# A change to a kernel

A Trainium2 kernel in raw Bass. Each change is traced through the code before it is run; then its result is given, and at the end why.

## The inputs

From the reference program:

~~~python
D_MODEL = 2048
BATCH = 1
SEQ = 256
DEPTH = 2
CHUNK = 64
N_META = 16
N_MIXERS = 2
N_S5_LAYERS = (DEPTH + 1) // 2
N_ATT_LAYERS = DEPTH // 2
EPS = 1e-6
S5_WIDTH = D_MODEL // 2
S5_GROUP = 16
S5_GROUPS = S5_WIDTH // S5_GROUP
S5_STATE = 64
DT_MIN = 1e-3
DT_MAX = 1e-1
HEAD_DIM = 64
N_HEADS = D_MODEL // HEAD_DIM
N_KV = N_HEADS // 8
GQA = N_HEADS // N_KV
Q_WIDTH = N_HEADS * HEAD_DIM
KV_WIDTH = N_KV * HEAD_DIM
WINDOW = 128
WINDOW_CHUNKS = WINDOW // CHUNK
REL_BUCKETS = 32
REL_MAX_DIST = 128
D_FF = 4 * D_MODEL
kernel_name = "hybrid_s5_swa_sink_streaming_trunk"
~~~

The reference program's inputs, by name, type and shape:

~~~text
x: float32 [1, 256, 2048]
meta_tokens: float32 [16, 2048]
norm_mix_gain: float32 [2, 2048]
norm_mlp_gain: float32 [2, 2048]
s5_w_in: float32 [1, 2048, 1024]
s5_log_dt: float32 [1, 64]
s5_a_re: float32 [1, 64, 64]
s5_a_im: float32 [1, 64, 64]
s5_b_re: float32 [1, 64, 64, 16]
s5_b_im: float32 [1, 64, 64, 16]
s5_c_re: float32 [1, 64, 16, 64]
s5_c_im: float32 [1, 64, 16, 64]
s5_d: float32 [1, 1024]
s5_w_glu: float32 [1, 1024, 1024]
s5_b_glu: float32 [1, 1024]
s5_w_out: float32 [1, 1024, 2048]
attn_w_qkv: float32 [1, 2048, 2560]
attn_q_gain: float32 [1, 64]
attn_k_gain: float32 [1, 64]
attn_sinks: float32 [1, 32]
attn_w_o: float32 [1, 2048, 2048]
rel_bias_table: float32 [32, 32]
mlp_w1: float32 [2, 2048, 8192]
mlp_w2: float32 [2, 8192, 2048]
~~~

## The kernel

This version passes the check below. Parts that the changes do not touch are left out, as marked.

~~~python
import math
from contextlib import ExitStack
import numpy as np
import concourse.bass as bass
from concourse import mybir
F32, F32R, I32 = mybir.dt.float32, mybir.dt.float32r, mybir.dt.int32
ACT, ALU, AX = mybir.ActivationFunctionType, mybir.AluOpType, mybir.AxisListType
D, NMETA, SEQ = 2048, 16, 256
L = NMETA + SEQ
KT = D // 128
EPS = 1e-6
WIDTH, GROUPS, GCH, STATE = D // 2, 64, 16, 64
CT = WIDTH // 128
PAIRS = GROUPS // 2
CHUNKS = L // 2
HD, NH, NKV = 64, 32, 4
CHUNK, NC = 64, SEQ // 64
HEADS = NH // NKV
KEYS = 2 * CHUNK + NMETA
MH = NMETA // 2
WIN = slice(MH, MH + 2 * CHUNK)
BLOCK = CHUNK + NMETA
RING = 4
N_IN = 16
H_GLU, H_OUT, H_MLP0 = 0, 8, 24
H_QKV = H_MLP0 + 256
H_WO = H_QKV + 40
H_MLP1 = H_WO + 32
H_END = H_MLP1 + 256
G_GLU, G_OUT, G_MLP0 = 0, 2, 6
G_QKV = G_MLP0 + 48
G_WO = G_QKV + 5
G_MLP1 = G_WO + 4
WO_ORDER = [(g, j) for g in (0, 1) for j in range(6)] + [(g, j) for g in (0, 1) for j in (6, 7)] \
    + [(g, j) for g in (2, 3) for j in range(8)]
W2_ORDER = [(0, 0), (0, 1), (1, 0), (1, 1), (0, 2), (0, 3), (1, 2), (1, 3)] + [(g, j) for g in (2, 3) for j in range(4)]
W2_BANK = [4, 6, 0, 2]
ENDS = ({7: 0, 15: 1, 19: 2, 23: 3, 27: 4, 31: 5},
        {7: 0, 15: 1, **{16 + k: 2 + g for k, (g, j) in enumerate(W2_ORDER) if j == 3}})
WO_ENDS = {WO_ORDER.index((g, 7)): g for g in range(4)}
WO_BANK = [0, 4, 0, 2]
BIAS_AFTER = (9, 12, 17, 20, 24, 28)
MAGIC = 12582912.0
MAGIC12 = MAGIC / 4096
V_GAIN, V_D, V_BGLU, V_QG, V_KG, NVEC = 0, 64, 72, 80, 81, 82
REL0 = L - 1
NREL = REL0 + CHUNK
NEG = -1.0e30
def shape_constants():
    p = np.arange(128)
    c = np.zeros((128, 6, 128), np.float32)
    c[:, 0] = np.eye(128)
    c[:, 1] = 1.0
    c[:, 2] = (p[:, None] // 64 == p[None] // 64) / 64.0
    c[:, 3] = p[:, None] // 64 == (p[None] // 16) % 2
    c[:, 4] = p[:, None] // 32 == p[None] // 32
    c[:, 5, 0:17] = 8 * np.arange(17)
# ... lines 58 to 63 stand in the diff
    far = np.minimum(8 + (far * np.float32(8)).astype(np.int32), 15)
    bucket = np.where(rel > 0, 16, 0) + np.where(n < 8, n, far)
    onehot = (np.arange(32)[:, None] == bucket[None]).astype(np.float32)
    return c.reshape(128, 768), np.ascontiguousarray(onehot)
def trunk(nc, x, meta, g_mix, g_mlp, w_in, log_dt, a_re, a_im, b_re, b_im, c_re, c_im, d_skip,
          w_glu, b_glu, w_out, w_qkv, q_gain, k_gain, sinks, w_o, rel_table, w1, w2,
          consts, onehot, out):
    ctx = ExitStack()
    sems = {}
    def sem(name):
        if name not in sems:
            sems[name] = ctx.enter_context(nc.semaphore(name))
        return sems[name]
    def sb(name, shape, dt=F32):
        return ctx.enter_context(nc.sbuf_tensor(name, shape, dt))
    def at(offset, name, shape, dt=F32):
        with ExitStack() as st:
            if offset:
                st.enter_context(nc.sbuf_tensor(f"below_{name}", [128, offset // 4], F32))
            return st.enter_context(nc.sbuf_tensor(name, shape, dt))
    BY_CHUNK = [[1, 2], [2, CHUNKS]]
    BOTH = [[0, 2], [1, 4 * CHUNKS]]
    META_ENDS = [[KEYS, 4], [MH + 2 * CHUNK, 2], [1, MH]]
    def twice(table, i):
        return view(table[:, 4 * i:4 * i + 4, :], BOTH)
    def by_pair(t):
        if not isinstance(t, bass.AP):
            t = t[:, :, :]
        return t.rearrange("p k (a c) -> p k a c", a=4)
    def view(ap, dims):
        return bass.AP(ap.tensor, ap.offset, [list(ap.ap[0])] + [list(d) for d in dims])
    with ctx:
        h = sb("h", [128, KT, L])
        raw = sb("raw", [128, RING, 2, 512])
        cst = sb("cst", [128, 6, 128])
        vecs = sb("vecs", [128, NVEC])
        hbglu = sb("hbglu", [128, 8])
        sinkb = sb("sinkb", [128, NH])
        var = sb("var", [128, L])
        rs0 = sb("rs0", [128, L])
        rstd = sb("rstd", [128, L])
        phase = sb("phase", [128, 4])
        ssqc = sb("ssqc", [128, 6])
        roots = sb("roots", [128, 4, 3])
        acc = ctx.enter_context(nc.psum_tensor("acc", [128, 8, 512], F32))
# ... lines 109 to 114 stand in the diff
        hg_hi = at(HG, "hg_hi", [128, KT, L], F32R)
        hg_lo = at(HG + 17408, "hg_lo", [128, KT, L], F32R)
        a_hi = at(A0, "a_hi", [128, CT, L], F32R)
        a_lo = at(A0 + 8704, "a_lo", [128, CT, L], F32R)
        rbuf = at(AR, "rbuf", [128, 4, L])
        asq = at(AR + 4352, "asq", [128, 4, L])
        sqb = at(AR + 8704, "sqb", [128, 4, L])
        ssq = at(AR + 13056, "ssq", [128, 4, L])
        hg = at(HG, "hg", [128, KT, L])
        wb = at(HG + 17408, "wb", [128, CT, 2, 2, 128])
        gt = at(HG + 17408, "gt", [128, CT, 2, L], F32R)
        g_hi, g_lo = gt[:, :, 0, :], gt[:, :, 1, :]
        u = at(A0, "u", [128, CT, L])
        rot = at(A0 + 8704, "rot", [128, 2, 4 * CHUNKS])
        angs = at(AR + 69760, "angs", [128, PAIRS, 25])
        ms2 = at(A0 + 11904, "ms2", [128, D // 8])
        angr = at(AR + 61568, "angr", [128, PAIRS, 25])
        ca = at(AR, "ca", [128, 2, 2, CT, 128])
        craw = at(AR, "craw", [128, 2, 4, 128])
        braw = at(AR + 16384, "braw", [PAIRS, 2, 2 * STATE * GCH])
        bp = at(AR + 16384, "bp", [128, 2, 2, PAIRS * 32])
        zc = [at(AR + 16384 + 4352 * k, f"zc{k}", [128, 2, 4 * CHUNKS]) for k in range(2)]
        zs = [at(AR + 25088, "zs0", [128, 2, 4 * CHUNKS]), at(AR + 32768, "zs1", [128, 2, 4 * CHUNKS])]
        tb = at(AR + 29440, "tb", [128, 2, CHUNKS])
        thb = at(AR + 30528, "thb", [128, 2, CHUNKS])
        ghb = at(AR + 31616, "ghb", [128, 2, CHUNKS])
        btmp = at(AR + 32768, "btmp", [128, 2, PAIRS, GCH])
        z = [at(A0 + 13056, "z0", [128, 2, 4 * CHUNKS]), at(AR + 37120, "z1", [128, 2, 4 * CHUNKS])]
        dssq = at(AR + 37120, "dssq", [128, 3, 128])
        biast = at(AR + 38656, "biast", [NH, NREL])
        oh = at(AR + 40000, "oh", [32, NREL])
        tbl = at(AR + 41344, "tbl", [32, NH])
        decay = [at(AR + 41472 + 2176 * k, f"decay{k}", [128, 4 * CHUNKS]) for k in range(2)]
        prow = at(AR + 41472, "prow", [PAIRS, 3, 128])
        dtrow = at(AR + 43008, "dtrow", [PAIRS, 2])
        kd = at(AR + 45824, "kd", [128, 2, CT, 128])
        warm = at(AR + 45824, "warm", [128, 128])
        prm = at(AR + 54016, "prm", [128, 27, PAIRS])
        cc = at(AR + 57472, "cc", [128, 2, PAIRS, GCH])
        cw = [at(AR + 61568 + 4096 * k, f"cw{k}", [128, 2, PAIRS, GCH]) for k in range(2)]
        bc = [at(AR + 73856 + 4096 * k, f"bc{k}", [128, 2, PAIRS, GCH]) for k in range(2)]
        vrow = at(AR + 84368, "vrow", [NVEC, 128])
        cosb = at(WS - 2048, "cosb", [128, PAIRS, CHUNKS])
        sinb = at(WS - 2048 + 17408, "sinb", [128, PAIRS, CHUNKS])
        xs = at(HG + 17408, "xs", [128, 2, D])
        ms = at(A0, "ms", [NMETA, D])
        s_sb = [at(AR + 4608 * k, f"s_sb{k}", [128, HEADS, KEYS]) for k in range(2)]
        e_sb = [at(AR + 9216 + 4608 * k, f"e_sb{k}", [128, HEADS, KEYS]) for k in range(2)]
        bias_w = at(AR + 18432, "bias_w", [128, NH, 128])
        bias_m = at(AR + 34816, "bias_m", [128, 2, NH, NMETA])
        qn = at(AR + 38912, "qn", [128, 4, SEQ])
        kk = at(AR + 43008, "kk", [128, NKV, (NC + 1) * BLOCK + NMETA])
        qmean = at(AR + 49664, "qmean", [128, SEQ])
        nsink = at(AR + 51200, "nsink", [128, NH])
        pnw = at(AR + 53760, "pnw", [128, HEADS, 128])
        pnm = at(AR + 57856, "pnm", [128, HEADS, NMETA])
        ptw = at(AR + 58368, "ptw", [128, HEADS, 128])
        ptm = at(AR + 62464, "ptm", [128, 128])
        small = at(AR + 62976, "small", [128, 18, HEADS])
        qsq = at(AR + 63552, "qsq", [128, 4, SEQ])
        o_sb = at(AR + 67648, "o_sb", [128, KT, SEQ])
        vpad = at(AR + 67648, "vpad", [128, 2, NMETA + CHUNK + SEQ])
        vmd = at(AR + 70336, "vmd", [128, 2, HEADS, NMETA])
        ksq = at(AR, "ksq", [128, 2, L])
# ... lines 179 to 185 stand in the diff
        hg3 = at(AR + 17408, "hg3", [128, 2, KT, L], F32R)
        hg3_hi, hg3_lo = hg3[:, 0, :, :], hg3[:, 1, :, :]
        gained = [(hg_hi, hg_lo)] * 3 + [(hg3_hi, hg3_lo)]
        def y_of(i):
            return acc[:, 6 + i % 2, 0:L].rearrange("p (r c) -> p r c", r=2)
        out_rows = at(HG, "out_rows", [128, 2, D])
        bias_dram = nc.dram_tensor("bias_by_distance", (NH, NREL), F32, kind="Internal").ap()
        s_raw = [sem(f"raw_landed{k}") for k in range(RING)]
        block = ctx.enter_context(nc.Block())
        def half(h0, i):
            return h0 if i is None else h0 + 32 * i
        def load_half(sp, h0, i, src):
            if h0 >= RING:
                sp.wait_ge(sem("lo_split"), half(h0 - RING + 1, i))
            else:
                sp.wait_ge(sem("in_used"), N_IN - RING + h0 + 1)
            sp.dma_start(raw[:, h0 % RING, :, :], src).then_inc(s_raw[h0 % RING], 16)
        def split_hi(act, h0, i=None):
            k = h0 % RING
            n = 16 * ((N_IN + h0) // RING + 1)
            act.wait_ge(s_raw[k], n if i is None else n + 16 * (32 // RING) * i)
            if h0 >= RING:
                act.wait_ge(sem("half_used"), half(h0 - RING + 1, i))
            nc.scalar.activation(whi[:, k, :, :], raw[:, k, :, :], ACT.Copy).then_inc(sem("hi_split"), 1)
        def split_lo(dve, h0, i=None):
            k = h0 % RING
            dve.wait_ge(sem("hi_split"), half(h0 + 1, i))
            nc.vector.tensor_tensor(wlo[:, k, :, :], raw[:, k, :, :], whi[:, k, :, :],
                                    ALU.subtract).then_inc(sem("lo_split"), 1)
        def mm_half(pe, h0, i, bset, xh, xl, kt, cols, first, last, packed=False, midway=None):
            pe.wait_ge(sem("lo_split"), half(h0 + 1, i))
            k, n_tok = h0 % RING, cols.stop - cols.start
            for n in range(4):
                if n == 2 and midway:
                    midway()
                for t in range(2):
                    for j, (w, xx) in enumerate(((whi, xh), (whi, xl), (wlo, xh))):
                        o = acc[:, bset + n // 2, SEQ * (n % 2):SEQ * (n % 2 + 1)] if packed \
                            else acc[:, 4 * bset + n, 0:n_tok]
                        m = nc.tensor.matmul(o, w[:, k, t, 128 * n:128 * n + 128], xx[:, kt + t, cols],
                                             start=first and t == 0 and j == 0 and not (packed and n % 2),
                                             stop=last and t == 1 and j == 2, skip_group_check=packed)
            m.then_inc(sem("half_used"), 1)
        ALLT, REAL = slice(0, L), slice(NMETA, L)
        def mm_group(pe, h0, i, g0, gi, xh, xl, halves, cols, ready=None):
            if g0 >= 2:
                pe.wait_ge(sem("group_out"), g0 - 1 if gi is None else g0 - 1 + 6 * gi)
            for j in range(halves):
                if ready:
                    ready(j)
                mm_half(pe, h0 + j, i, g0 % 2, xh, xl, 2 * j, cols, j == 0, j == halves - 1)
# ... lines 237 to 290 left out
        def mlp_pe(pe, H, G, layer, c, cols):
            h0, g0 = H + 32 * c, G + 6 * c
            atok = slice(0, cols.stop - cols.start)
# ... lines 294 to 309 left out
        def mm_wide(pe, h0, bset, kt, first, last):
            pe.wait_ge(sem("lo_split"), h0 + 1)
            k = h0 % RING
            for n in range(4):
                for t in range(2):
                    cols = slice(128 * n, 128 * n + 128)
                    nc.tensor.matmul(acc[:, 4 * bset + n, :], whi[:, k, t, cols], hg3[:, :, kt + t, REAL],
                                     start=first and t == 0, stop=False, skip_group_check=True)
                    m = nc.tensor.matmul(acc[:, 4 * bset + n, 0:SEQ], wlo[:, k, t, cols], hg3_hi[:, kt + t, REAL],
                                         start=False, stop=last and t == 1, skip_group_check=True)
            m.then_inc(sem("half_used"), 1)
        def mlp1_pe(pe, c):
# ... lines 322 to 335 left out
            for kk_, (g, j) in enumerate(W2_ORDER):
# ... lines 337 to 339 left out
                if j == 0 and c == 0:
                    for tb in range(2):
                        for t in range(4):
                            nc.tensor.matmul(acc[:, bank + tb, 128 * t:128 * t + 128],
                                             h[:, 4 * g + t, NMETA + 128 * tb:NMETA + 128 * tb + 128], ident,
                                             start=t == 0, stop=False, skip_group_check=True)
# ... lines 346 to 349 left out
                for t in range(2):
                    for tb in range(2):
                        rows = slice(128 * tb, 128 * tb + 128)
                        for n, (xx, w) in enumerate(((a_hi, whi), (a_lo, whi), (a_hi, wlo))):
                            m = nc.tensor.matmul(acc[:, bank + tb, :], xx[:, 2 * j + t, rows], w[:, k, t, :],
                                                 start=c > 0 and j == 0 and t == 0 and n == 0,
                                                 stop=j == 3 and t == 1 and n == 2, skip_group_check=True)
                m.then_inc(sem("half_used"), 1)
        def mlp_dve(dve, H, G, layer, c, i, cols, last_chunk):
# ... lines 359 to 367 left out
            for j in range(32):
                ends = ENDS[layer].get(j)
                if ends is not None:
# ... lines 371 to 374 left out
                    if ends < 2:
# ... lines 376 to 383 left out
                        nc.vector.scalar_tensor_tensor(
                            out=rbuf[:, :, 0:n], in0=src, scalar=0.0,
                            in1=view(rstd[:, cols], [[0, 4], [1, n]]),
# ... lines 387 to 405 left out
        def bias_load(eng, k):
# ... lines 407 to 411 left out
            else:
                pr, par = (k - 2) // 2, k % 2
                first = REL0 - NMETA - CHUNK * (2 * pr + par + 1) + 1
                eng.dma_start(bias_m[64 * par:64 * par + 64, pr, :, :],
# ... lines 416 to 450 left out
        ANGLE_PART = [slice(0, 8), slice(8, PAIRS)]
# ... lines 452 to 459 left out
        def _(sp):
# ... lines 461 to 489 left out
            def stream(h0, w, n_groups, halves, col0=0):
                for g in range(n_groups):
                    for j in range(halves):
                        src = w[256 * j:256 * j + 256, col0 + 512 * g:col0 + 512 * g + 512]
                        load_half(sp, h0 + halves * g + j, None, src.rearrange("(t p) n -> p t n", p=128))
# ... lines 495 to 518 left out
        def _(pe):
# ... lines 520 to 609 left out
            pe.wait_ge(sem("steps_landed"), 16)
# ... lines 611 to 631 left out
            for tb in range(2):
                nc.tensor.matmul(acc[:, 4, NMETA + 128 * tb:NMETA + 128 * tb + 128], ones, dssq[:, tb, :],
                                 start=True, stop=True, skip_group_check=True)
            nc.tensor.matmul(acc[:, 4, 0:NMETA], ones[0:NMETA, :], dssq[0:NMETA, 2, 0:NMETA], start=True, stop=True,
                             skip_group_check=True).then_inc(sem("stat_ready"), 1)
# ... lines 637 to 639 left out
            def responses(power, tiles, last=False):
# ... lines 641 to 646 left out
                for i in tiles:
                    o = acc[:, power, 64 * i:64 * i + 64]
                    for part in range(2):
                        m = nc.tensor.matmul(o, bp[:, power, part, 128 * i:128 * i + 128],
                                             cc[:, part, 4 * i:4 * i + 4, :],
                                             start=part == 0 and i == 0, stop=part == 1,
                                             skip_group_check=True)
                if last:
                    m.then_inc(sem("kd_tr"), 1)
            def s5_in(i):
# ... lines 657 to 661 left out
                for part in range(2):
                    for r in range(2):
                        for a in range(4):
                            rows = slice(32 * a, 32 * a + 32)
                            m = nc.tensor.matmul(acc[:, 2 + a, CHUNKS * part:CHUNKS * (part + 1)],
                                                 wb[rows, i, 1 - r, part, :], u[rows, i, r::2],
                                                 start=part == 0 and r == 0, stop=r == 1,
                                                 skip_group_check=True)
                m.then_inc(sem("v_ready"), 1)
            def s5_out(i):
# ... lines 672 to 678 left out
                for r, power, s in ((0, 0, 0), (1, 1, 0), (1, 0, 1)):
                    nc.tensor.matmul(acc[:, bank, CHUNKS * r:CHUNKS * (r + 1)], kd[:, power, i, :],
                                     u[:, i, s::2], start=r == 0, stop=False, skip_group_check=True)
# ... lines 682 to 685 left out
                for r in range(2):
                    for part, zz, k in ((0, zc, 0), (1, zc, 1), (1, zs, 0), (0, zs, 1)):
                        for a in range(4):
                            m = nc.tensor.matmul(
                                acc[32 * a:32 * a + 32, bank, CHUNKS * r + 1:CHUNKS * (r + 1)],
                                ca[:, r, part, i, 32 * a:32 * a + 32], zz[i % 2][:, k, CHUNKS * a:CHUNKS * (a + 1) - 1],
                                start=False, stop=zz is zs and k == 1, skip_group_check=True)
# ... lines 693 to 750 left out
            def q_stat(n):
# ... lines 752 to 754 left out
                for t in range(4):
                    m = nc.tensor.matmul(acc[32 * t:32 * t + 32, 2, 0:SEQ], block64[:, 0::4], qsq[:, t, :],
                                         start=True, stop=True, skip_group_check=True)
                m.then_inc(sem("q_stat"), 1)
            def q_turn(n):
                pe.wait_ge(sem("q_mean"), n + 1)
                for pr in range(2):
                    m = tr(acc[:, 2, SEQ + 128 * pr:SEQ + 128 * pr + 128], qmean[:, 128 * pr:128 * pr + 128], ident)
                m.then_inc(sem("q_turned"), 1)
            def scores(s):
                n, pr = s // 2, s % 2
                if s == 0:
                    pe.wait_ge(sem("kk_landed"), 64)
                else:
                    pe.wait_ge(sem("s_read"), s)
                if s and s % 2 == 0:
                    pe.wait_ge(sem("o_out"), s)
                for t in range(4):
                    for par in range(2):
                        rows = slice(64 * par, 64 * par + 64)
                        bank, col = (4 + par, KEYS * t) if t < 3 else (6 + par, 2 * KEYS)
                        for cp in range(2):
                            c = 2 * pr + cp
                            keys = kk[rows, n, BLOCK * c:BLOCK * c + 2 * (BLOCK + MH)]
                            m = nc.tensor.matmul(
                                acc[64 * cp:64 * cp + 64, bank, col:col + KEYS].rearrange("p (b k) -> p b k", b=2),
                                qn[rows, t, CHUNK * c:CHUNK * c + CHUNK],
                                keys.rearrange("p (b k) -> p b k", b=2)[:, :, 0:KEYS // 2],
                                start=True, stop=True, skip_group_check=True)
                m.then_inc(sem("s_ready"), 1)
            def turn_probs(s):
                pe.wait_ge(sem("p_ready"), s + 1)
                pe.wait_ge(sem("p_high_ready"), s + 1)
                if s % 2 == 0:
                    pe.wait_ge(sem("s_read"), s + 2)
                if s:
                    pe.wait_ge(sem("pt_ready"), s)
                for hh in range(HEADS):
                    tr(acc[:, 2 + hh // 4, 128 * (hh % 4):128 * (hh % 4) + 128], pnw[:, hh, :], ident)
                tr(acc[:, 6, 0:128], pnm[:, :, :].rearrange("p a b -> p (a b)"),
                   ident).then_inc(sem("t_ready"), 1)
            def values(s):
                n, pr = s // 2, s % 2
                pe.wait_ge(sem("pt_ready"), s + 1)
                if s:
                    pe.wait_ge(sem("o_out"), s)
                halves = [slice(64 * par, 64 * par + 64) for par in range(2)]
                for cp in range(2):
                    for par in range(2):
                        o = acc[halves[par], 7, :].rearrange("p (t c q) -> p t c q", t=4, c=2)[:, :, cp, :]
                        nc.tensor.matmul(o, vw[:, 2 * pr + cp, n, :],
# ... lines 806 to 814 stand in the diff
                    q_turn(n)
                    scores(2 * n)
                if j == 2:
                    scores(2 * n + 1)
                if j == 4:
                    turn_probs(2 * n)
                if j == 5:
                    values(2 * n)
                if j == 6:
                    turn_probs(2 * n + 1)
                if j == 7 and n == NKV - 1:
                    values(2 * n + 1)
            for g in range(5):
                if g == 1:
                    pe.wait_ge(sem("var_ready"), 2)
                if g >= 3:
                    values(2 * (g - 3) + 1)
                if g == 1:
                    pe.wait_ge(sem("group_out"), G_QKV)
                if g >= 3:
                    pe.wait_ge(sem("group_out"), G_QKV + g)
                if g == 2:
                    pe.wait_ge(sem("kv_read"), 1)
                def ready(j):
                    if g == 0 and j % 2 == 0:
                        pe.wait_ge(sem("hg_ready"), 4 + j // 2 + 1)
                    if g == 0 and j == 6:
                        pe.wait_ge(sem("group_out"), G_QKV)
                        norm_pe(pe, 2, STAT_BANK[2], ALLT)
                    if g == 1 and j == 1:
                        kv_stats()
                if g == 0:
                    mm_group(pe, H_QKV, None, G_QKV, None, hg_hi, hg_lo, 8, ALLT, ready)
                    continue
                for j in range(8):
                    ready(j)
                    midway = None
                    if j == 0 and g > 2:
                        midway = lambda: q_stat(g - 2)
                    if j == 1 and g == 2:
                        midway = lambda: attend(0, 0)
                    mm_half(pe, H_QKV + 8 * g + j, None, 4 if g == 1 else 0, hg_hi, hg_lo, 2 * j, REAL, j == 0, j == 7, True,
                            midway)
                    if g == 2 and j == 0:
                        q_stat(0)
                    elif g >= 2:
                        attend(g - 2, j)
            values(5)
            for k, (g, j) in enumerate(WO_ORDER):
                if j == 0:
                    if g == 0:
                        pe.wait_ge(sem("group_out"), G_WO)
                    if g == 1:
                        pe.wait_ge(sem("s_read"), 8)
                    if g == 2:
                        pe.wait_ge(sem("group_out"), G_WO + 1)
                if k == 0:
                    pe.wait_ge(sem("o_first"), 1)
                elif g == 0 and (j == 1 or j % 2 == 0):
                    pe.wait_ge(sem("o_ready"), j // 2 + 1)
                mm_half(pe, H_WO + k, None, WO_BANK[g], o_hi, o_lo, 2 * j, slice(0, SEQ), j == 0, j == 7, True,
                        (lambda: q_stat(3)) if k == 0 else None)
                if k < 8:
                    attend(3, k)
            for c in range(8):
                mlp1_pe(pe, c)
        @block.scalar
# ... lines 882 to 888 stand in the diff
            def x_unit(n):
                act.wait_ge(sem("x_tr"), n + 1)
                b = 2 + 2 * (n % 2)
                for t in range(2):
                    op = nc.scalar.activation(hg[:, 2 * n + t, :], acc[:, b + t, 0:L], ACT.Copy,
                                              scale=vecs[:, 2 * n + t:2 * n + t + 1])
                op.then_inc(sem("hg0_ready"), 1)
                nc.scalar.activation(h[:, 2 * n:2 * n + 2, :], acc[:, b:b + 2, 0:L], ACT.Copy).then_inc(sem("x_out"), 1)
            def turns(src, dst_half, dst_full, ready, done):
                act.wait_ge(sem(ready), 1)
                nc.scalar.activation(dst_full, src, ACT.Sin, scale=SIN_FULL)
                nc.scalar.activation(dst_half, src, ACT.Sin, scale=SIN_FULL / 2).then_inc(sem(done), 1)
            def spread(dst, src, ready, n, done):
                act.wait_ge(sem(ready), n)
                for g in range(2):
                    ps = slice(64 * g, 64 * g + 64)
                    op = nc.scalar.activation(dst[ps, :, :].rearrange("p k (q g c) -> p k q g c", g=2, c=GCH)[:, :, :, g, :],
                                              src[ps, :, :, :], ACT.Copy)
                op.then_inc(sem(done), 1)
            x_unit(0)
            x_unit(1)
            turns(P(F1), P(SH), P(SN), "turn_ready", "turn_sines")
            def squares(part):
                act.wait_ge(sem("sums_zero"), 1)
                for b in range(2):
                    cols = slice(1024 * part, 1024 * part + 1024)
                    op = nc.scalar.activation(xs[:, b, cols], xs[:, b, cols], ACT.Square,
                                              accum_out=ssqc[:, 2 * part + b:2 * part + b + 1])
                return op
            x_unit(2)
            x_unit(3)
            act.wait_ge(sem("start_tr"), 1)
            nc.scalar.activation(vecs[:, KT:], acc[:, 6, KT:NVEC], ACT.Copy).then_inc(sem("start_out"), 1)
            act.wait_ge(sem("start_tr"), 2)
            nc.scalar.activation(biast[:, :], acc[0:NH, 7, 0:NREL], ACT.Copy).then_inc(sem("start_out"), 1)
            squares(0)
            act.dma_start(cst[:, 2, :], consts[:, 256:384]).then_inc(sem("cst_landed"), 16)
            act.wait_ge(sem("ms2_landed"), 16)
            nc.scalar.activation(ms2[:, :], ms2[:, :], ACT.Square, accum_out=ssqc[:, 4:5])
            for n in range(4, 8):
                x_unit(n)
            squares(1).then_inc(sem("ssqc_ready"), 1)
            for part in range(2):
                act.wait_ge(sem("c_tr"), part + 1)
                nc.scalar.activation(cc[:, part, :, :], acc[:, 4 + part, :].rearrange("p (q c) -> p q c", c=GCH),
                                     ACT.Copy, scale=(1.0, -1.0)[part]).then_inc(sem("cc_out"), 1)
            act.wait_ge(sem("bp_zero"), 1)
            spread(bp[:, 0, :, :], bc[0], "bc_ready", 1, "bp_ready")
            act.wait_ge(sem("bp_zero"), 2)
# ... lines 938 to 943 left out
            def decays(i):
# ... lines 945 to 950 left out
                for a in range(4):
                    op = nc.scalar.activation(decay[i % 2][:, CHUNKS * a + 1:CHUNKS * (a + 1)], view(ones[:, 0:1], [[0, CHUNKS - 1]]), ACT.Copy,
# ... lines 953 to 969 left out
            def responses_out():
                act.wait_ge(sem("kd_tr"), 1)
                act.wait_ge(sem("steps_landed"), 16)
                for g in range(2):
                    for q in range(4):
                        op = nc.scalar.activation(kd[:, :, :, 32 * q + 16 * g:32 * q + 16 * g + 16],
                                                  acc[:, 0:2, :].rearrange("p k (i q c) -> p k i q c", i=CT, c=GCH)[:, :, :, q, :],
                                                  ACT.Copy, scale=mask8[:, 2 * q + g:2 * q + g + 1])
# ... lines 978 to 992 left out
            for i in range(CT):
# ... lines 994 to 1007 left out
                nc.scalar.activation(view(g_hi[:, i, :], BY_CHUNK), ghb[:, :, :], ACT.Copy, scale=0.5).then_inc(sem("g_hi_ready"), 1)
# ... lines 1009 to 1043 left out
            def exps(s):
# ... lines 1045 to 1049 left out
                for half_ in range(2):
                    act.wait_ge(sem("max_ready"), 2 * s + half_ + 1)
                    hs = slice(4 * half_, 4 * half_ + 4)
# ... lines 1053 to 1056 left out
            def turned(s):
# ... lines 1058 to 1060 left out
                nc.scalar.activation(ptm[:, :].rearrange("p (c q) -> p c q", q=CHUNK)[:, :, ::-1],
# ... lines 1062 to 1068 left out
            def out_hi(n):
# ... lines 1070 to 1073 left out
                rows = (slice(None), slice(4 * n if n else 2, 4 * n + 4))
                nc.scalar.activation(o_hi[rows], o_sb[rows], ACT.Copy).then_inc(sem("o_hi_ready"), 1)
# ... lines 1076 to 1121 left out
        def _(pool):
            tt = nc.gpsimd.tensor_tensor
            rows = [(V_GAIN + 16 * k, (g_mix, g_mlp)[k % 2][k // 2].rearrange("(a b) -> a b", b=128)) for k in (1, 2, 3)]
            rows += [(V_D, d_skip[0].rearrange("(a b) -> a b", b=128)),
                     (V_BGLU, b_glu[0].rearrange("(a b) -> a b", b=128))]
            for r0, src in rows:
# ... lines 1128 to 1161 left out
            for n in range(NKV):
# ... lines 1163 to 1165 left out
            for s in range(8):
# ... lines 1167 to 1171 left out
                tt(pnw[:, 0:4, :], e[:, :, WIN], view(rd, [[1, 4], [0, 128]]), ALU.mult)
                tt(pnm[:, 0:4, :].rearrange("p h (b k) -> p h b k", b=2), view(e, META_ENDS), view(rd, [[1, 4], [0, 2], [0, MH]]),
                   ALU.mult).then_inc(sem("p_ready"), 1)
        @block.vector
        def _(dve):
# ... lines 1177 to 1186 left out
            v.tensor_copy(prow[:, 2, :].rearrange("q (g p) -> q g p", g=2),
                          view(dtrow[:, :], [[1, 2], [0, STATE]])).then_inc(sem("dt_spread"), 1)
# ... lines 1189 to 1221 left out
            def params_2():
# ... lines 1223 to 1225 left out
                n_ = view(steps, [[0, PAIRS], [1, 25]])
                dve.wait_ge(sem("turn_ready"), 1)
                dve.wait_ge(sem("steps_landed"), 16)
# ... lines 1229 to 1246 left out
                a = step(tt(angs[:, :, :], view(P(FH), wide), n_, ALU.mult))
# ... lines 1248 to 1258 left out
                a = step(tt(angr[:, :, :], view(P(FL), wide), n_, ALU.mult))
# ... lines 1260 to 1305 left out
            def scale(dst, src, swapped, re, im, sign, done):
                f_re = view(P(re), [[0, 2], [1, PAIRS], [0, GCH]])
                f_im = view(P(im - 1), [[PAIRS, 2], [1, PAIRS], [0, GCH]]) if sign < 0 \
                    else view(P(im), [[-PAIRS, 2], [1, PAIRS], [0, GCH]])
# ... lines 1310 to 1312 left out
            def angle_sums(k):
                q = ANGLE_PART[k]
                n = q.stop - q.start
                tt(cosb[:, q, :].rearrange("p q (a b) -> p q a b", b=8),
                   view(angs[:, q, :], [[25, n], [1, 17], [0, 8]]),
                   view(angs[:, q, 17:18], [[25, n], [0, 17], [1, 8]]), ALU.add).then_inc(sem("angle_sum"), 1)
# ... lines 1319 to 1322 left out
            def u_out(i):
# ... lines 1324 to 1326 left out
                tt(u[:, i:i + n, :], acc[:, b:b + n, 0:L], view(rstd[:, :], [[0, n], [1, L]]),
# ... lines 1328 to 1352 left out
            scale(bc[0], acc[:, 6:8, :].rearrange("p k (c q) -> p k q c", c=GCH),
                  view(acc[:, 7, :], [[-512, 2], [1, PAIRS], [PAIRS, GCH]]), FRE, FIM, -1, "bc_ready")
# ... lines 1355 to 1372 left out
            link(stt(out=vecs[:, V_KG:V_KG + 1], in0=vecs[:, V_QG:V_QG + 1], scalar=HD ** -0.5,
                     in1=vecs[:, V_KG:V_KG + 1], op0=ALU.mult, op1=ALU.mult))
            dve.wait_ge(sem("cos_ready"), 1)
            def rotate_in(i):
                zz = z[i % 2]
                vin = view(acc[:, 2:6, 0:2 * CHUNKS], [[CHUNKS, 2], [512, 4], [1, CHUNKS]])
# ... lines 1379 to 1423 left out
            def s5_low(i):
                dve.wait_ge(sem("g_hi_ready"), i + 1)
                stt(out=view(g_lo[:, i, :], BY_CHUNK), in0=ghb[:, :, :], scalar=0.5, in1=view(g_hi[:, i, :], BY_CHUNK),
# ... lines 1427 to 1454 left out
            for j in range(8):
                if j % 4 == 3:
# ... lines 1457 to 1461 left out
                    for q in range(2):
                        part = slice(2 * q, 2 * q + 2)
# ... lines 1464 to 1466 left out
                    for q in range(2):
                        dve.wait_ge(sem("z_hi_ready"), 2 * g + q + 1)
                        tiles = slice(4 * g + 2 * q, 4 * g + 2 * q + 2)
# ... lines 1470 to 1490 left out
            def q_root(n):
                dve.wait_ge(sem("q_turned"), n + 1)
                var_q, root, t = small[:, 14:16, :], small[:, 12:14, :], small[:, 16:18, :]
                v.tensor_copy(var_q, acc[:, 2, SEQ:].rearrange("p (c h x) -> p c h x", c=2, h=HEADS)[:, :, :, 0]
# ... lines 1495 to 1500 left out
            def read_scores(s, half_):
                p, root = s_sb[s % 2], small[:, 12 + s % 2, :]
                if half_ == 0:
# ... lines 1504 to 1506 left out
                    link(tt(p[:, 0:4, :].rearrange("p (t b) k -> p b t k", b=2),
                            acc[:, 4:6, 0:2 * KEYS].rearrange("p b (t k) -> p b t k", k=KEYS),
                            view(root, [[1, 2], [2, 2], [0, KEYS]]), ALU.mult))
                else:
                    tt(p[:, 4:8, :], acc[:, 4:8, 2 * KEYS:3 * KEYS],
                       view(root[:, 4:8], [[1, 4], [0, KEYS]]), ALU.mult).then_inc(sem("s_read"), 1)
            def softmax_max(s, half_):
                n, pr, b = s // 2, s % 2, 6 * (s % 2)
                hs = slice(4 * half_, 4 * half_ + 4)
# ... lines 1516 to 1520 left out
                ends = view(p, META_ENDS)
# ... lines 1522 to 1529 left out
            def softmax_den(s, half_):
                b = 6 * (s % 2)
                hs = slice(4 * half_, 4 * half_ + 4)
# ... lines 1533 to 1535 left out
                if half_:
# ... lines 1537 to 1540 left out
                    tt(pnw[:, hs, :], e[:, :, WIN], view(rd, [[1, 4], [0, 128]]), ALU.mult)
                    tt(pnm[:, hs, :].rearrange("p h (b k) -> p h b k", b=2), view(e, META_ENDS),
                       view(rd, [[1, 4], [0, 2], [0, MH]]), ALU.mult).then_inc(sem("p_high_ready"), 1)
            def out_low(n):
# ... lines 1545 to 1548 left out
                rows = (slice(None), slice(4 * n if n else 2, 4 * n + 4))
                tt(o_lo[rows], o_sb[rows], o_hi[rows], ALU.subtract).then_inc(sem("o_ready"), 1)
# ... lines 1551 to 1560 left out
                    dve.wait_ge(sem("sink_landed"), 16)
                    link(ts(nsink[:, :], sinkb[:, :], -1.0, None, ALU.mult))
                q_root(n)
                read_scores(2 * n, 0)
                softmax_max(2 * n, 0)
                read_scores(2 * n, 1)
                softmax_max(2 * n, 1)
            def first_division(n):
                softmax_den(2 * n, 0)
                read_scores(2 * n + 1, 0)
                read_scores(2 * n + 1, 1)
                softmax_den(2 * n, 1)
            for j in range(40):
                g = j // 8
                if j == 6:
                    norm_rstd_dve(dve, 2, ALLT)
                if j % 8 == 7:
                    dve.wait_ge(sem("half_used"), H_QKV + j + 1)
                    b = 4 * ((G_QKV + g) % 2)
                    if g == 0:
                        tt(kvb[:, :, :], acc[:, b:b + 4, 0:L], view(rstd[:, :], [[0, 4], [1, L]]),
                           ALU.mult).then_inc(sem("group_out"), 1)
                        dve.wait_ge(sem("group_out"), G_QKV + 1)
                        dve.wait_ge(sem("kv_zero"), 1)
                        v.tensor_copy(vpad[:, :, 0:NMETA], kvb[:, 2:4, 0:NMETA])
                        v.tensor_copy(vpad[:, :, NMETA + CHUNK:], kvb[:, 2:4, NMETA:])
                        v.tensor_copy(vmd[:, :, :, :], view(kvb[:, 2:4, 0:NMETA], [[L, 2], [0, HEADS], [1, NMETA]])
                                      ).then_inc(sem("v_spread"), 1)
                    else:
                        FIRST_Q = 4 if g == 1 else 0
                        if g > 1:
                            dve.wait_ge(sem("s_ready"), 2 * g - 2)
                        tt(qn[:, :, :].rearrange("p t (c q) -> p (t c) q", q=CHUNK)[:, :, ::-1],
                           acc[:, FIRST_Q:FIRST_Q + 2, :].rearrange("p b (c q) -> p (b c) q", q=CHUNK),
                           view(rstd[:, REAL], [[0, 4], [1, SEQ]]), ALU.mult).then_inc(sem("group_out"), 1)
                    if g == 4:
                        out_low(0)
                if j == 15:
                    q_mean(0)
                if g >= 2 and j % 8 == 0:
                    if g > 2:
                        q_mean(g - 2)
                    first_scores(g - 2)
                if g >= 2 and j % 8 == 1:
                    first_division(g - 2)
                split_lo(dve, H_QKV + j + RING)
                if j == 9:
                    dve.wait_ge(sem("kv_stat"), 1)
                    ts(kv_[:, :, :], acc[:, 0:2, 0:L], EPS, None, ALU.add).then_inc(sem("kv_mean"), 1)
# ... lines 1610 to 1617 stand in the diff
                    newton(ky[:, :, :], kv_[:, :, :], ksq[:, :, :])
                    for n in range(NKV):
                        ps = slice(64 * (n % 2), 64 * (n % 2) + 64)
                        gain = vecs[ps, V_KG:V_KG + 1]
                        blocks = kk[ps, n, 0:(NC + 1) * BLOCK].rearrange("p (c k) -> p c k", k=BLOCK)
                        stt(out=blocks[:, 1:, MH:MH + CHUNK],
                            in0=kvb[ps, n // 2, NMETA:].rearrange("p (c k) -> p c k", k=CHUNK), scalar=gain,
                            in1=ky[ps, n // 2, NMETA:].rearrange("p (c k) -> p c k", k=CHUNK), op0=ALU.mult, op1=ALU.mult)
                        for end, m0 in ((0, 0), (MH + CHUNK, MH)):
                            op = stt(out=blocks[:, :, end:end + MH],
                                     in0=view(kvb[ps, n // 2, m0:m0 + MH], [[0, NC + 1], [1, MH]]), scalar=gain,
                                     in1=view(ky[ps, n // 2, m0:m0 + MH], [[0, NC + 1], [1, MH]]),
                                     op0=ALU.mult, op1=ALU.mult)
                    op.then_inc(sem("kk_half"), 1)
                if g >= 2:
                    attend(g - 2, j % 8)
            out_low(1)
            for j in range(32):
                if j in WO_ENDS:
                    g = WO_ENDS[j]
                    dve.wait_ge(sem("half_used"), H_WO + j + 1)
                    dst = h[:, 4 * g:4 * g + 4, REAL]
                    tt(dst, dst, acc[:, WO_BANK[g]:WO_BANK[g] + 2, :].rearrange("p b (t n) -> p (b t) n", t=2),
                       ALU.add).then_inc(sem("group_out"), 1)
                if j == 0:
                    q_mean(3)
                    first_scores(3)
                if j == 1:
                    out_low(2)
                    first_division(3)
                split_lo(dve, H_WO + j + RING)
                if j < 8:
                    attend(3, j)
                if j == 9:
                    out_low(3)
                if j in WO_ENDS:
                    norm_dve(dve, 3, WO_ENDS[j], REAL)
            mlp_dve(dve, H_MLP1, G_MLP1, 1, 0, None, REAL, False)
            with dve.Fori(1, 7) as c:
                mlp_dve(dve, H_MLP1, G_MLP1, 1, None, c, REAL, False)
            mlp_dve(dve, H_MLP1, G_MLP1, 1, 7, None, REAL, True)
_INS = ["x", "meta_tokens", "norm_mix_gain", "norm_mlp_gain", "s5_w_in", "s5_log_dt", "s5_a_re", "s5_a_im",
        "s5_b_re", "s5_b_im", "s5_c_re", "s5_c_im", "s5_d", "s5_w_glu", "s5_b_glu", "s5_w_out", "attn_w_qkv",
        "attn_q_gain", "attn_k_gain", "attn_sinks", "attn_w_o", "rel_bias_table", "mlp_w1", "mlp_w2"]
def kernel(**inputs):
    import concourse.bacc as bacc
    from concourse.bass_utils import run_bass_kernel_spmd
    nc = bacc.Bacc("TRN2", target_bir_lowering=False, num_devices=1)
    consts, onehot = shape_constants()
    arrays, args = {}, []
    for name, a in [(n, inputs[n]) for n in _INS] + [("consts", consts), ("onehot", onehot)]:
        a = np.ascontiguousarray(a)
# ... lines 1670 to 1675 left out
~~~

## The check

Each version is built for the chip and then run in the instruction-level simulator with its race detector on. The run must end, and the outputs must be finite and agree with the reference within bounds. A version can fail by a data race, a semaphore race, a deadlock, NaN or inf, wrong values, a read of memory that it has not written, or a refusal by the build. The simulator fills memory that was never written with NaN and refuses most reads of bytes that still belong to an earlier tile. The race detector takes semaphore waits and drains, with what follows from them, as order. Queue order serves between TensorE's matmuls and transposes, except in the row-tile case below; on another engine it does not order a compute instruction's write after an earlier compute instruction's read, whatever the distance. It also counts as data races, when nothing orders them, two engines on one PSUM bank and 32-partition quadrant, reads included; two matmuls from different row tiles of one tiling mode into one bank and quadrant; and two Pool instructions in which different Q7 cores both read or both write the same 16 partitions, the cores being counted from each operand's start partition. A wait on an engine's compute instruction covers its earlier compute instructions. Most reads of SBUF or PSUM bytes last written under another tensor's name are refused, padding included.

## Change 1, to the kernel above

~~~diff
--- before.py
+++ after.py
@@ -58,6 +58,7 @@
     c[:, 5, 17:25] = np.arange(8)
     c[:, 5, 32:40] = p[:, None] // 16 == np.arange(8)[None]
     c[:, 5, 40:56] = p[:, None] % 16 == np.arange(16)[None]
+    c[:, 5, 56:58] = p[:, None] // 16 % 2 == np.arange(2)[None]
     rel = np.arange(NREL) - REL0
     n = np.abs(rel)
     far = np.log(np.maximum(n, 1).astype(np.float32) / np.float32(8)) / np.float32(math.log(16))
@@ -109,6 +110,7 @@
         ident, ones, block64 = cst[:, 0, :], cst[:, 1, :], cst[:, 2, :]
         mask2, mask32 = cst[:, 3, :], cst[:, 4, :]
         steps, mask8, mask16 = cst[:, 5, 0:25], cst[:, 5, 32:40], cst[:, 5, 40:56]
+        parity = cst[:, 5, 56:58]
         HG, A0, AR, WS = 0, 34816, 52224, 139264
         whi = at(WS, "whi", [128, RING, 2, 512], F32R)
         wlo = at(WS + 16384, "wlo", [128, RING, 2, 512], F32R)
@@ -179,7 +181,7 @@
         kv_ = at(AR + 2176, "kv_", [128, 2, L])
         ky = at(AR + 4352, "ky", [128, 2, L])
         vw = at(A0, "vw", [128, NC, NKV, HD])
-        vm = at(A0 + 4096, "vm", [128, NKV, HEADS, HD])
+        vm = at(A0 + 4096, "vm", [128, NKV, 2, HD])
         kvb = at(A0 + 12288, "kvb", [128, 4, L])
         o_hi = at(HG, "o_hi", [128, KT, SEQ], F32R)
         o_lo = at(HG + 17408, "o_lo", [128, KT, SEQ], F32R)
@@ -806,9 +808,9 @@
                                          ptw[:, par::2, CHUNK * cp:CHUNK * cp + CHUNK],
                                          start=cp == 0, stop=False, skip_group_check=True)
                 for t in range(4):
-                    for par in range(2):
-                        m = nc.tensor.matmul(acc[halves[par], 7, 128 * t:128 * t + 128], vm[:, n, 2 * t + par, :],
-                                             ptm[:, :], start=False, stop=True, skip_group_check=True)
+                    rows = slice(32 * t, 32 * t + 32)
+                    m = nc.tensor.matmul(acc[:, 7, 128 * t:128 * t + 128], vm[rows, n, :, :].rearrange("p b d -> p (b d)"),
+                                         ptm[rows, :], start=False, stop=True, skip_group_check=True)
                 m.then_inc(sem("o_made"), 1)
             def attend(n, j):
                 if j == 0:
@@ -882,7 +884,7 @@
         def _(act):
             act.dma_start(cst[:, 0, :], consts[:, 0:128]).then_inc(sem("ident_landed"), 16)
             act.dma_start(vrow[0:KT, :], g_mix[0].rearrange("(a b) -> a b", b=128)).then_inc(sem("gain_landed"), 16)
-            act.dma_start(cst[:, 5, 0:56], consts[:, 640:696]).then_inc(sem("steps_landed"), 16)
+            act.dma_start(cst[:, 5, 0:58], consts[:, 640:698]).then_inc(sem("steps_landed"), 16)
             act.wait_ge(sem("gain_tr"), 1)
             nc.scalar.activation(vecs[:, 0:KT], acc[:, 7, 0:KT], ACT.Copy).then_inc(sem("gain_out"), 1)
             act.wait_ge(sem("gain_out"), 1)
@@ -1610,8 +1612,8 @@
                     v.tensor_copy(vw[:, :, :, :].rearrange("p c (t n) d -> p t c (n d)", t=2),
                                   acc[:, 2:4, :].rearrange("p t (c e) -> p t c e", c=NC))
                     for t in range(2):
-                        op = tt(vm[:, 2 * t:2 * t + 2, :, :], view(acc[:, t, 384:512], [[HD, 2], [0, HEADS], [1, HD]]),
-                                view(mask8, [[0, 2], [1, HEADS], [0, HD]]), ALU.mult)
+                        op = tt(vm[:, 2 * t:2 * t + 2, :, :], view(acc[:, t, 384:512], [[HD, 2], [0, 2], [1, HD]]),
+                                view(parity, [[0, 2], [1, 2], [0, HD]]), ALU.mult)
                     op.then_inc(sem("kv_read"), 1)
                 if j == 10:
                     dve.wait_ge(sem("k_root"), 1)
~~~

### Trace

1. The diff, hunk by hunk.
- Hunk 1: `shape_constants` fills `c[:, 5, 56:58]` with `p // 16 % 2 == b`; flat columns 696:698 of `consts`.
- Hunk 2: new view `parity = cst[:, 5, 56:58]`, shape [128, 2].
- Hunk 3: `vm` shrinks from [128, 4, 8, 64] to [128, 4, 2, 64] at the same offset `A0 + 4096`.
- Hunk 4: in `values`, eight 128-row matmuls into bank 7 become four 32-row matmuls; operands `vm[rows, ...]` and `ptm[rows, :]`, output `acc[:, 7, 128*t:128*t+128]`; `o_made` stays on the last.
- Hunk 5: the `steps_landed` DMA widens from 56 to 58 columns.
- Hunk 6: the VectorE write of `vm` uses 2 copies and `parity` in place of 8 copies and `mask8`; it reads banks 0 and 1, and increments `kv_read`.

2. The constant and its load. Slab 5 starts at flat column 5 × 128 = 640, so `c[:, 5, 56:58]` is flat 696:698. The DMA reads `consts[:, 640:698]`, 58 columns, into `cst[:, 5, 0:58]`, 58 columns. Shapes agree. It is still one DMA with `then_inc(sem("steps_landed"), 16)`, so every wait for 16 keeps its meaning. Columns 56:58 are written under the name `cst`.

3. Is `parity` read before it lands? The only reader is the VectorE `tt` at `j == 9` of the QKV loop. `params_2` holds `dve.wait_ge(sem("steps_landed"), 16)` on that engine, in the S5 part of the program. The call of `params_2` is left out; its tables `angs` and `angr` feed the S5 layer, which stands before the QKV loop. That wait on the full 16 covers columns 56:58.

4. Space and names for `vm`. The old size is 4 × 8 × 64 × 4 = 8192 bytes, from A0+4096 to A0+12288, where `kvb` starts. The new size is 4 × 2 × 64 × 4 = 2048 bytes, ending at A0+6144. `vw` ends at A0+4096. No overlap is added, and the tensor only shrinks.

5. The write of `vm`. For t = 0 the output is `vm[:, 0:2, :, :]`, shape [128, 2, 2, 64]; for t = 1 it is `vm[:, 2:4, :, :]`. All four heads n are written. The first input has dims `[[64, 2], [0, 2], [1, 64]]` and spans 128 columns from 384, inside the bank. The second has `[[0, 2], [1, 2], [0, 64]]` and reads the two parity columns. One input is in PSUM and one in SBUF, which VectorE allows. So `vm[p, n, b, d] = V[p, n, d]` where `p // 16 % 2 == b`, else 0. The read of banks 0 and 1 stays behind `dve.wait_ge(sem("kv_stat"), 1)`, and `kv_read` is on the last `tt`. TensorE reaches `values` after `pe.wait_ge(sem("kv_read"), 1)` at g == 2, which orders the read of `vm` after its write.

6. The arithmetic. `pnm` is [128, 8 heads, 16 meta keys]; after the transpose in `turn_probs`, row p of `ptm` is head p // 16, key p % 16. The old matmul for (t, par) contracted over 128 rows with `vm[:, n, 2t+par, :]`, nonzero only on rows of head 2t+par, and wrote partitions 64·par to 64·par+63, columns 128t to 128t+127.
- t = 0: rows 0:32 hold heads 0 and 1. Stationary column b·64+d is nonzero on rows 0:16 for b = 0 and 16:32 for b = 1. Output partitions 0:64 get head 0, and 64:128 get head 1.
- t = 2: rows 64:96, heads 4 and 5; 4 % 2 = 0 and 5 % 2 = 1; columns 256:384.
- t = 3: rows 96:128, heads 6 and 7; columns 384:512.
Each equals the old sum, so the intended values are unchanged.

7. Accumulation flags. The window matmuls write `acc[halves[par], 7, :]` with `start=cp == 0`. Trip (cp 0, par 0) clears the bits of bank 7 on quadrants 0 and 1, trip (0, 1) on quadrants 2 and 3; the cp = 1 trips find clear bits and overwrite. After four trips all 512 columns on all four quadrants are written. The new matmuls have `start=False` and add onto set bits. Nothing is lost here.

8. Operand legality. The stationary operand is [32, 128], the moving operand [32, 128], both fp32 in SBUF and both starting at partition 32t, one of 0, 32, 64, 96. The output starts at partition 0 and has 128 columns inside one bank. The Trainium skill, page "TensorE: Matmul & The Clock Gate", states that the row tile follows the start partition of the two operands, at 0, 32, 64 or 96. `(b d)` merges two adjacent contiguous dims of `vm`. The operands are legal, and each t lands in its own row tile.

9. The neighbours on TensorE. Are the four new matmuls ordered among themselves?

| t | row tile | bank | quadrants | columns |
|---|---|---|---|---|
| 0 | 0 | 7 | 0–3 | 0:128 |
| 1 | 32 | 7 | 0–3 | 128:256 |
| 2 | 64 | 7 | 0–3 | 256:384 |
| 3 | 96 | 7 | 0–3 | 384:512 |

All four have the same shape, 32 rows by 128 columns of the array, hence one tiling mode. The loop body is `rows = ...` and one `nc.tensor.matmul`; there is no wait or drain in it, and the only increment, `m.then_inc(sem("o_made"), 1)`, follows the loop. The same page of the Trainium skill says matmuls in distinct row groups run concurrently, starting a few nanoseconds apart. The page "PSUM — Partial Sum Buffer" says different row tiles may not access one bank at the same time, that software must synchronise them, and that disjoint columns of a bank and quadrant still collide. The check names this case: queue order does not serve across row tiles. Trips t = 0 and t = 1 are therefore two unordered writes from different row tiles into bank 7 on all four quadrants. The pair first occurs in `values(0)`, at g = 2, j = 5.

10. Does this disagree with the passing code? `s5_in` uses `rows = slice(32 * a, ...)` with output `acc[:, 2 + a, ...]`: one bank per row tile. `scores` uses banks `4 + par` and `6 + par` for row tiles `64 * par`: again one bank each. The removed matmuls read all 128 rows, so they shared one row tile and differed only in column tile. Hunk 4 is the printed place where row tiles of one tiling mode share a bank with nothing between them.

11. Removed block. The inner `par` loop held no wait, and `o_made` still counts one per `values` call, so semaphore values are unchanged and no new cycle arises. The reader of bank 7 and the write of `ptm` are partly left out; the waits `pt_ready` and `o_out` at the head of `values` are untouched.

12. Weighing. Constants, shapes, space, values, flags and semaphore counts all close. The build should accept the operands. One fault remains, and it is present on every schedule: the four row-tiled matmuls into bank 7 with nothing between them. The forecast is that the race detector reports a PSUM bank conflict in the first call of `values`.

Verdict before the run: it fails with a data race (chance of passing: 4 in 100).

### Result

The version failed with a data race.

~~~text
PsumBankConflict: PSUM bank conflict (core 0): PE WRITE(acc) and the earlier PE WRITE(acc) both use PSUM bank 7, partitions 0-31, and nothing orders them: the earlier instruction is PE instruction #8034 and engine PE is only synchronized with PE instructions through #8005. PSUM collision: two Tensor Engine matmuls from different row tiles (stationary operands at SBUF partitions 0 and 32, tiling mode 32x128) write the same PSUM bank quadrant (partitions 0-127 and 0-127) without ordering. The PE array runs different row tiles of one tiling mode concurrently; on trn2 this is NRT error 1004 (PSUM_COLLISION) at 4 or more fp32 columns per matmul and silently wrong sums at 1-2 columns.
Prior Instruction I-9424 :  PE Matmult out=[dt.float32@acc_set+3584:[[4096, 128], [1, 128]]] in=[dt.float32@ptm_set:[[128, 32], [1, 128]], dt.float32@vm_set:[[512, 32], [1, 128]]] start_tensor_calc=False stop_tensor_calc=True tile_size=(32, 128) tile_position=(0, 0) 
Current Instruction I-9425 :  PE Matmult out=[dt.float32@acc_set+3712:[[4096, 128], [1, 128]]] in=[dt.float32@ptm_set+4096:[[128, 32], [1, 128]], dt.float32@vm_set+16384:[[512, 32], [1, 128]]] start_tensor_calc=False stop_tensor_calc=True tile_size=(32, 128) tile_position=(32, 0) 
~~~

## Trying a fix

Step 9 found it. I-9424 (t = 0, `tile_position=(0, 0)`) and I-9425 (t = 1, `tile_position=(32, 0)`) both write bank 7 in mode 32x128. PE is synchronized only through #8005, before #8034. Each of the three handovers in hunk 4's loop needs a completion wait.

~~~diff
--- before.py
+++ after.py
@@ -810,6 +810,10 @@
                 for t in range(4):
                     rows = slice(32 * t, 32 * t + 32)
+                    if t:
+                        pe.wait_ge(sem("meta_tile_done"), 3 * s + t)
                     m = nc.tensor.matmul(acc[:, 7, 128 * t:128 * t + 128], vm[rows, n, :, :].rearrange("p b d -> p (b d)"),
                                          ptm[rows, :], start=False, stop=True, skip_group_check=True)
+                    if t < 3:
+                        m.then_inc(sem("meta_tile_done"), 1)
                 m.then_inc(sem("o_made"), 1)
             def attend(n, j):
~~~

Each trip with t > 0 waits for its predecessor's completion. `values` runs once for each s from 0 to 7 in order, and each call adds three, so 3 * s + t is exact and TensorE waits only on earlier instructions of its own. The `o_made` count stays. The window matmuls use another tiling mode. The new risks are one more semaphore and a hidden fault in left-out readers; both look small. Chance of passing: 90 in 100.

The patched version passed the check.

The run confirms that three completion waits per call order the four matmuls and that count and values pass; the patched version was not run on a chip. The patch cures the fault and keeps all the hunks of the change. It gives up the overlap of the four row tiles in the array, and adds one semaphore.

## Why change 1 failed

The rule that decides the case stands in the Trainium skill, "PSUM — Partial Sum Buffer": different row tiles of one tiling mode may not write one bank and quadrant at once, and software must order them. Disjoint columns do not help. On a chip error 1004 is to be expected at this width (not run).

Before the change the eight matmuls read all 128 rows and shared one row tile, so queue order served.

The trace in hindsight. Step 9 decided it: its table of row tile, bank, quadrants and columns holds, down to the pair t = 0 and t = 1.

Step 3 rested on the left-out call of `params_2`, step 6 on the partly left-out write of `ptm` for its row layout, and step 11 on the left-out reader of bank 7. Step 9 placed the pair in `values(0)`; the message does not name the call, so that is likely only.

The first result settled that the build accepts the 32-row operands of step 8. The patched version passed with the same operands, the `parity` columns and the smaller `vm`, so the outputs agree with the reference within bounds, which bears out steps 3 to 7. The trace named no second fault, and the run of the patched version shows none.

To carry over. When a change slices matmul operands to partitions starting at 0, 32, 64 or 96, list row tile, bank and quadrants for each matmul. Different row tiles of one tiling mode need separate banks or quadrants, or a wait or an explicit drain between them; disjoint columns and queue order do not serve.
